# A change to a kernel

A Trainium2 kernel in raw Bass. Each change is traced through the code before it is run; then its result is given, and at the end why.

## The inputs

From the reference program:

~~~python
D_MODEL = 1024
BATCH = 1
SEQ = 256
DEPTH = 1
RNN_WIDTH = 1024
RNN_BLOCKS = 16
RNN_BLOCK_DIM = RNN_WIDTH // RNN_BLOCKS
CONV_WIDTH = 4
LRU_C = 8.0
N_HEADS = 8
HEAD_DIM = 128
ATTN_WIDTH = N_HEADS * HEAD_DIM
ROPE_DIM = HEAD_DIM // 4
ROPE_THETA = 500000.0
MOBA_BLOCK = 256
MOBA_TOPK = 3
Q_CHUNK = 256
N_EXPERTS = 32
TOP_K = 4
D_EXPERT = 1024
SWIGLU_LIMIT = 7.0
SWIGLU_ALPHA = 1.702
EXPERT_ROWS = 256
EPS = 1e-6
NEG = -1e30
kernel_name = 'hybrid_rglru_moba_moe'
_drawn_inputs = setup_inputs
def setup_inputs(seed: int = 0) -> dict:
    key = jax.random.key(seed)
    ks = jax.random.split(key, 21)
    f32 = jnp.float32
    def nrm(k, shape, scale):
        return jax.random.normal(k, shape, f32) * scale
    in_cols = 2 * RNN_WIDTH + 3 * ATTN_WIDTH + 2 * D_MODEL
    u = jax.random.uniform(ks[9], (DEPTH, RNN_WIDTH), f32, minval=0.9, maxval=0.999)
    s_lam = u ** (1.0 / LRU_C)
    return {
        'x': nrm(ks[0], (BATCH, SEQ, D_MODEL), 1.0),
        'norm_mix_g': 1.0 + nrm(ks[1], (DEPTH, D_MODEL), 0.02),
        'w_in': nrm(ks[2], (DEPTH, D_MODEL, in_cols), D_MODEL ** -0.5),
        'conv_w': nrm(ks[3], (DEPTH, CONV_WIDTH, RNN_WIDTH), CONV_WIDTH ** -0.5),
        'conv_b': nrm(ks[4], (DEPTH, RNN_WIDTH), 0.01),
        'lru_wx': nrm(ks[5], (DEPTH, RNN_BLOCKS, RNN_BLOCK_DIM, RNN_BLOCK_DIM), RNN_BLOCK_DIM ** -0.5),
        'lru_bx': nrm(ks[6], (DEPTH, RNN_WIDTH), 0.01),
        'lru_wa': nrm(ks[7], (DEPTH, RNN_BLOCKS, RNN_BLOCK_DIM, RNN_BLOCK_DIM), RNN_BLOCK_DIM ** -0.5),
        'lru_ba': nrm(ks[8], (DEPTH, RNN_WIDTH), 0.01),
        'lru_a_param': jnp.log(s_lam) - jnp.log1p(-s_lam),
        'w_proj_rnn': nrm(ks[10], (DEPTH, RNN_WIDTH, D_MODEL), RNN_WIDTH ** -0.5),
        'w_proj_attn': nrm(ks[11], (DEPTH, ATTN_WIDTH, D_MODEL), ATTN_WIDTH ** -0.5),
        'w_out': nrm(ks[12], (DEPTH, D_MODEL, D_MODEL), D_MODEL ** -0.5),
        'norm_ffn_g': 1.0 + nrm(ks[13], (DEPTH, D_MODEL), 0.02),
        'router_w': nrm(ks[14], (DEPTH, D_MODEL, N_EXPERTS), D_MODEL ** -0.5),
        'router_b': nrm(ks[15], (DEPTH, N_EXPERTS), 0.01),
        'expert_w_gu': nrm(ks[16], (DEPTH, N_EXPERTS, D_MODEL, 2 * D_EXPERT), D_MODEL ** -0.5),
        'expert_b_gu': nrm(ks[17], (DEPTH, N_EXPERTS, 2 * D_EXPERT), 0.01),
        'expert_w_down': nrm(ks[18], (DEPTH, N_EXPERTS, D_EXPERT, D_MODEL), D_EXPERT ** -0.5),
        'expert_b_down': nrm(ks[19], (DEPTH, N_EXPERTS, D_MODEL), 0.01),
        'norm_final_g': 1.0 + nrm(ks[20], (D_MODEL,), 0.02),
    }
def setup_inputs(seed=0):
    import zlib
    import numpy as np
    out = dict(_drawn_inputs(seed))
    spreads = {}
    factors = {'lru_bx': 21.683,
     'lru_ba': 34.255,
     'expert_b_gu': 8.0,
     'expert_b_down': 8.0,
     'norm_final_g': 8.727,
     'router_b': 2.706}
    for name, (base, spread) in spreads.items():
        noise = np.random.default_rng([zlib.crc32(name.encode()), seed]).standard_normal(out[name].shape)
        drawn = base * np.exp(spread * noise) if base else spread * noise
        out[name] = __import__('jax').numpy.asarray(drawn.astype(out[name].dtype))
    for name, factor in factors.items():
        out[name] = (out[name] * factor).astype(out[name].dtype)
    return out
~~~

## The kernel

This version passes the check below. Parts that the changes do not touch are left out, as marked.

~~~python
from contextlib import ExitStack
import numpy as np
import concourse.bass as bass
from concourse import mybir
D = 1024
T = 256
P = 128
KT = D // P
TT = T // P
H = 8
N_E = 32
TOP_K = 4
SLOTS = 64
PASSES = T // SLOTS
PER_PASS = N_E + 1
HALF = D // 2
EPS = 1e-6
# ... lines 18 to 28 stand in the diff
SPLIT = (4, 2)
LAST_ROWS = ((0, 0, 2), (0, 2, 4), (1, 0, 2), (1, 2, 3), (1, 3, 4))
N_BLK = 20
PIECES = 4
# ... lines 33 to 40 left out
def program(nc, x, vecs, rope, w_in, lru_wx, lru_wa, w_proj_rnn, w_proj_attn, w_out,
# ... lines 42 to 47 left out
    with ctx:
        def sb(name, shape, dt=f32):
            return ctx.enter_context(nc.sbuf_tensor(name, shape, dt))
        def sem(name):
            return ctx.enter_context(nc.semaphore(name))
# ... lines 53 to 58 left out
        w_hi = at("w_hi", 32, [P, PIECES, KT, P], f32r)
        w_lo = at("w_lo", 48, [P, PIECES, KT, P], f32r)
        w_hi_rows = at("w_hi_rows", 32, [P, PIECES, 2, 512], f32r)
        w_lo_rows = at("w_lo_rows", 48, [P, PIECES, 2, 512], f32r)
        xc = at("xc", 64, [P, KT, T])
# ... lines 64 to 70 left out
        z_q, z_k = at("z_q", 96, [P, KT, T]), at("z_k", 104, [P, KT, T])
        x_both = at("x_both", 112, [P, 2, KT, T], f32r)
        x_hi, x_lo = x_both[:, 0], x_both[:, 1]
        v_sb = at("v_sb", 184, [P, 4 * D])[:, :].rearrange("p (t c) -> p t c", t=TT)[:, :, 0:D]
        z_x, z_gate = at("z_x", 128, [P, KT, T]), at("z_gate", 136, [P, KT, T])
        z_gr, z_ga = at("z_gr", 144, [P, TT, D]), at("z_ga", 152, [P, TT, D])
        o_lo = at("o_lo", 128, [P, KT, T], f32r)
        xs = at("xs", 168, [P, TT, D])
# ... lines 79 to 85 left out
        x_sb = at("x_sb", 160, [P, TT, D])
        gu = [[at(f"gu{par}_{m}", 96 * par + 32 * m, [P, GU_RUN, 2 * D]) for m in range(2)] for par in range(2)]
        dn = [at(f"dn{r}", kb, [P, DN_RUN, D]) for r, kb in enumerate((64, 80, 203))]
# ... lines 89 to 92 left out
        g1, l1, act_s = (at(n, 168 + 2 * i, [P, 512]) for i, n in enumerate(("g1", "l1", "act_s")))
# ... lines 94 to 101 left out
        y_hold = at("y_hold", 168, [P, 4, HALF])
        squares = at("squares", 160, [P, TT, D], bf16)
        fin = at("fin", 188, [P, TT, D])
        part = [at(f"part{i}", kb, [P, TT, D], bf16) for i, kb in enumerate((160, 164, 192))]
        b4 = at("b4", 196, [P, HALF])
        bdn4, gT4 = at("bdn4", 200, [P, HALF]), at("gT4", 202, [P, T])
# ... lines 108 to 120 left out
        ident = sb("ident", [P, P])
# ... lines 122 to 126 left out
        ss, rstd = stat[:, 0:2], stat[:, 2:4]
# ... lines 128 to 142 left out
        ps = ctx.enter_context(nc.psum_tensor("ps", [P, 8, 512], f32))
        hn_rows = hn[:, :, :].rearrange("q t (k p) -> q t k p", k=KT)
        x_rows = x_sb[:, :, :].rearrange("q t (p k) -> q t k p", k=KT)
# ... lines 146 to 149 left out
        x_landed = [sem(f"x_landed{t}") for t in range(TT)]
        gathered_part, xg_part = sem("gathered_part"), sem("xg_part")
        first_landed, spare_ready = [sem(f"first_landed{i}") for i in range(2)], sem("spare_ready")
        w_landed = [sem(f"w_landed{i}") for i in range(LAND)]
        hi_ready, lo_ready, filled, evicted = sem("hi_ready"), sem("lo_ready"), sem("filled"), sem("evicted")
        summed = sem("summed")
# ... lines 156 to 160 left out
             "vec", "rope", "wx", "wa", "b4", "rw", "rbb", "bdn", "gfin", "out"))
        rot_landed = [sem("rotq_landed"), sem("rotk_landed")]
        consts_ready, pool_step = sem("consts_ready"), sem("pool_step")
# ... lines 164 to 169 stand in the diff
        xc_ready, rope_done = sem("xc_ready"), sem("rope_done")
        gates_filled, gates_read, tanh_done, a_ready = (sem(n) for n in (
            "gates_filled", "gates_read", "tanh_done", "a_ready"))
# ... lines 173 to 216 left out
        def piece(q):
            u, p = q // PIECES, q % PIECES
            if by_row(q):
                return land[u % LAND][:, 2 * p:2 * p + 2, :]
            return land[u % LAND][:, :, p * P:(p + 1) * P]
        def split_to(q, hi):
            p = q % PIECES
            if by_row(q):
                return (w_hi_rows if hi else w_lo_rows)[:, p]
            return (w_hi if hi else w_lo)[:, p]
        block = ctx.enter_context(nc.Block())
        @block.sync
        def _(sp):
            for t in range(TT):
                sp.dma_start(x_sb[:, t, :], x[0, t * P:(t + 1) * P, :]).then_inc(x_landed[t], 16)
# ... lines 232 to 245 left out
            def load_half(row, h, room):
                src = w_dn_rows[ds(row + h * HALF, HALF), :].rearrange("(p j) n -> p j n", p=P)
# ... lines 248 to 264 left out
            for u, src in enumerate(blocks):
                if u >= LAND:
                    sp.wait_ge(lo_ready, PIECES * (u - LAND + 1))
# ... lines 268 to 275 left out
                if u == 1:
                    for q in range(4):
                        sp.dma_start(b4[32 * q:32 * q + 32, :], b_gu[0, :, q * HALF:(q + 1) * HALF]).then_inc(
# ... lines 279 to 288 left out
                if u == 17:
                    sp.wait_ge(filled, 29)
# ... lines 291 to 301 left out
                if u == 16:
                    sp.wait_ge(filled, 28)
                    load_early(1, 1)
            sp.wait_ge(filled, 36)
# ... lines 306 to 309 left out
            for m in range(2):
                sp.wait_ge(lo_ready, 76 + 4 * m)
                load_early(0, m)
            sp.wait_ge(filled, 40)
# ... lines 314 to 359 left out
            src = [w_dn_rows[(N_E - 1) * D + h * HALF:(N_E - 1) * D + (h + 1) * HALF, :].rearrange(
                "(p j) n -> p j n", p=P) for h in range(2)]
            for i, (h, a, b) in enumerate(LAST_ROWS):
# ... lines 363 to 376 left out
            sp.dma_start(out[0, P:2 * P, HALF:D], fin[:, 1, HALF:D]).then_inc(out_landed, 16)
            sp.wait_ge(out_landed, 16 * 3)
        @block.gpsimd
        def _(pool):
# ... lines 381 to 385 left out
            link(pool.memset(ident[:, :], 0.0))
            pool.affine_select(out=ident[:, :], in_=ident[:, :], compare_op=ALU.not_equal, fill=1.0, base=0,
                               pattern=[[-1, P]], channel_multiplier=1).then_inc(consts_ready, 1)
            link(pool.memset(causal[:, :], 0.0))
            link(pool.affine_select(out=causal[:, :], in_=causal[:, :], compare_op=ALU.is_ge, fill=NEG, base=0,
                                    pattern=[[-1, P]], channel_multiplier=1))
            link(pool.memset(ones[:, :], 1.0))
            pool.affine_select(out=tri[:, :], in_=ones[:, :], compare_op=ALU.is_ge, fill=0.0, base=-1,
                               pattern=[[1, P]], channel_multiplier=-1).then_inc(consts_ready, 1)
            link(pool.iota(iota[:, :], pattern=[[1, SLOTS]], base=1, channel_multiplier=0,
                           allow_small_or_imprecise_dtypes=True))
            link(pool.memset(ident4[:, :], 0.0))
            for q in range(4):
                ins = pool.affine_select(out=ident4[:, :], in_=ident4[:, :], compare_op=ALU.not_equal, fill=1.0,
                                         base=-32 * q, pattern=[[-1, N_E + 1]], channel_multiplier=1)
# ... lines 401 to 403 left out
            pool.wait_ge(filled, 2 * N_BLK)
            pool.memset(zrow[:, :], 0.0).then_inc(zrow_ready, 1)
            pool.tensor_copy(ident_b[:, :], ident[:, :]).then_inc(identb_ready, 1)
            pool.wait_ge(rstd2_ready, 1)
            for q in range(4):
                ks = slice(2 * q, 2 * q + 2)
                pool.tensor_scalar(hn_rows[:, 1, ks], x_rows[:, 1, ks], rstd2[:, 1:2], None, ALU.mult).then_inc(hn_part, 1)
        @block.tensor
        def _(pe):
            mm = nc.tensor.matmul
            def keep_clock(bank, n):
                for _ in range(n):
                    mm(ps[:, bank, :], ones[:, :], ones[:, :].unsqueeze(1).to_broadcast([P, 4, P]),
                       start=True, stop=True)
            pe.wait_ge(consts_ready, 1)
# ... lines 419 to 455 stand in the diff
                    p = q % PIECES
                    ks = (2 * p, 2 * p + 1)
                    end = p == PIECES - 1
                    pe.wait_ge(hi_ready, q + 1)
                    if mixing:
                        pe.wait_ge(mixhi_ready, p + 1)
                    def times_hi(t, src):
                        rows = slice(t * P, (t + 1) * P)
                        for k in ks:
                            mm(ps[:, bank + t, :], src[:, k, rows], w_hi_rows[:, p, k % 2, :],
                               start=k == 0 and src is src_hi, stop=False)
                    def times_lo(t):
                        rows = slice(t * P, (t + 1) * P)
                        for k in ks:
                            last = mm(ps[:, bank + t, :], src_hi[:, k, rows], w_lo_rows[:, p, k % 2, :],
                                      start=False, stop=k == KT - 1)
                        return last
                    if mixing:
                        for t in range(TT):
                            times_hi(t, src_hi)
                        pe.wait_ge(mix_ready, p + 1)
                        for t in range(TT):
                            times_hi(t, src_lo)
                        pe.wait_ge(lo_ready, q + 1)
                        for t in range(TT):
                            last = times_lo(t)
                    elif end:
                        for t in range(TT):
                            times_hi(t, src_hi)
                            times_hi(t, src_lo)
                            if t == 0:
                                pe.wait_ge(lo_ready, q + 1)
                            last = times_lo(t)
                            if t == 0 and h >= 32:
                                last.then_inc(first_half, 1)
                    else:
                        for t in range(TT):
                            times_hi(t, src_hi)
                            times_hi(t, src_lo)
                        pe.wait_ge(lo_ready, q + 1)
                        for t in range(TT):
                            last = times_lo(t)
                    if c == 0 and between:
                        between()
                last.then_inc(filled, 1)
            def lru_gates(i):
# ... lines 502 to 507 left out
                for j in range(2):
                    for odd in range(2):
                        rows = slice(64 * odd, 64 * odd + 64)
                        last = mm(ps[:, 4 + i % 2 * 2 + odd, j * T:(j + 1) * T], w_gates[rows, 2 * i + j, :],
# ... lines 512 to 525 stand in the diff
                if i == 0:
                    pe.wait_ge(rope_done, 4)
                    pe.wait_ge(gates_read, KT)
                if i >= 2:
                    pe.wait_ge(negmax_ready, i - 1)
                q, k = z_q[:, i, :], z_k[:, i, :]
                mm(ps[:, 4 + i % 2, 0:P], q[:, 0:P], k[:, 0:P], start=True, stop=True)
                mm(ps[:, 4 + i % 2, P:384], q[:, P:T], k, start=True, stop=True).then_inc(s_filled, 1)
            def transpose_p(i):
# ... lines 535 to 537 left out
                for c in range(3):
                    last = nc.tensor.transpose(ps[:, 6, c * P:(c + 1) * P], s_sb[i % 2][:, c * P:(c + 1) * P],
                                               ident[:, :])
                last.then_inc(pT_filled, 1)
            def times_v(i):
                pe.wait_ge(pT_ready, i + 1)
                if i == 0:
                    pe.wait_ge(evicted, 20)
# ... lines 546 to 549 left out
                mm(o[:, 0:P], v0, pT[i % 2][:, 0:P], start=True, stop=True)
                mm(o[:, P:T], v0, pT[i % 2][:, P:T], start=True, stop=False)
                mm(o[:, P:T], v1, pT[i % 2][:, T:384], start=False, stop=True).then_inc(o_filled, 1)
            for h in range(16, 20):
                if h == 19:
# ... lines 555 to 561 stand in the diff
                if h % 2 == 0:
                    pe.wait_ge(evicted, h - 2)
                by_rows_of(h, h // 2 % 2 * 2, x_hi, x_lo)
# ... lines 565 to 570 left out
            for h in range(28, 32):
                if h % 2 == 0:
                    pe.wait_ge(evicted, h - 2)
# ... lines 574 to 576 left out
            def turn_mix(b):
                pe.wait_ge(mixr_done, 4)
                pe.wait_ge(mixsum_ready, 2 * b + 2)
                for j in (2 * b, 2 * b + 1):
                    for c in range(2):
                        for t in range(TT):
                            last = nc.tensor.transpose(ps[:, j, c * T + t * P:c * T + (t + 1) * P],
                                                       z_ga[:, t, (2 * j + c) * P:(2 * j + c + 1) * P], ident[:, :])
# ... lines 585 to 590 left out
            def transpose_x1(n):
                pe.wait_ge(x1_ready, 2)
                for c in range(2):
                    for t in range(TT):
                        last = nc.tensor.transpose(ps[:, n, c * T + t * P:c * T + (t + 1) * P],
                                                   x_sb[:, t, (2 * n + c) * P:(2 * n + c + 1) * P], ident[:, :])
                last.then_inc(x1T_filled, 1)
            def transpose_rest(t):
                pe.wait_ge(x1_ready, 2 + t + 1)
                for c in range(4):
                    last = nc.tensor.transpose(ps[:, 2 + t, c * P:(c + 1) * P],
                                               x_sb[:, t, (4 + c) * P:(5 + c) * P], ident[:, :])
                last.then_inc(x1T_filled, 1)
            def logits(t, ks):
                for k in ks:
                    last = mm(ps[:, t, 0:N_E], x1T[:, k, t * P:(t + 1) * P], rw[:, k, :],
# ... lines 607 to 624 left out
            def open_y(*ks):
                for k in ks:
                    for t in range(TT):
                        mm(ps[:, 2 * t + k // 4, k % 4 * P:(k % 4 + 1) * P], x1T[:, k, t * P:(t + 1) * P],
                           ident[:, :], start=k in (6, 2), stop=False, is_transpose=True)
            def add_bias(par, start=True):
                for c in range(2):
                    for h in range(2):
                        rows = slice(32 * (2 * c + h), 32 * (2 * c + h) + 32)
                        mm(ps[64 * h:64 * h + 64, 4 + c, :], bsel[par][rows, :], b4[rows, :], start=start, stop=False)
# ... lines 635 to 643 left out
            mm(ps[:, 7, 0:N_E], tri[:, :], maskb[:, 0, :], start=True, stop=True)
            mm(ps[:, 7, N_E:2 * N_E], ones[:, :], maskb[:, 0, :], start=True, stop=False)
            mm(ps[:, 7, N_E:2 * N_E], tri[:, :], maskb[:, 1, :], start=False, stop=True)
            mm(ps[:, 7, 64:96], ones[:, :], maskb[:, 0, :], start=True, stop=False)
            mm(ps[:, 7, 64:96], ones[:, :], maskb[:, 1, :], start=False, stop=True).then_inc(pos_filled, 1)
            open_y(4, 5, 2)
            def gather(buf, bank=6):
                for k in range(KT):
                    for n, (t, q) in enumerate((t, q) for t in range(TT) for q in range(3)):
                        last = mm(ps[:, bank, k * SLOTS:(k + 1) * SLOTS], part[q][:, t, k * P:(k + 1) * P],
                                  sel[buf][:, t, 0:SLOTS], start=n == 0, stop=n == 3 * TT - 1)
                last.then_inc(gathered, 1)
            def gather_row(k):
# ... lines 657 to 661 left out
                to = ps[:, 6 + k % 2, k // 2 * SLOTS + k % 2 * T:(k // 2 + 1) * SLOTS + k % 2 * T]
# ... lines 663 to 837 left out
            def step(E, par, first=False, whole=True, before_whole=True, gained=0, gather_first=False):
# ... lines 839 to 849 left out
                elif not first:
# ... lines 851 to 863 left out
            def last_step():
# ... lines 865 to 873 left out
                for i, (h, a, b) in enumerate(LAST_ROWS):
# ... lines 875 to 887 left out
                for t in range(TT):
                    for h in range(2):
                        rows = slice(64 * h, 64 * h + 64)
                        last = mm(ps[:, 2 * t + h, :], wT[1][rows, t * P:(t + 1) * P].bitcast(f32), y_last[rows, :],
# ... lines 892 to 899 left out
            def spread_gain(h):
                mm(ps[:, 7, :], ident[0:1, 0:1].to_broadcast([1, P]), gfin[0:1, h * HALF:(h + 1) * HALF],
# ... lines 902 to 904 left out
            step(STEPS, 0, first=True, whole=False, before_whole=False, gained=1)
# ... lines 906 to 915 left out
            def again(p):
                pe.wait_ge(held, p)
                for b in range(4):
                    mm(ps[:, b, :], ident[:, :], y_hold[:, b, :], start=True, stop=False)
# ... lines 920 to 924 left out
                for b in range(4):
                    last = mm(ps[:, b, :], zrow[0:1, :], ones[0:1, :].unsqueeze(1).to_broadcast([1, 4, P]),
# ... lines 927 to 929 left out
        @block.scalar
        def _(act):
            A = nc.scalar.activation
# ... lines 933 to 948 stand in the diff
                    act.wait_ge(filled, (q - PIECES) // 2 + 1)
                A(split_to(q, True), piece(q), ACT.Copy).then_inc(hi_ready, 1)
            def evict(h):
                act.wait_ge(filled, h + 1)
# ... lines 953 to 960 stand in the diff
                    for t in range(TT):
                        A(z[:, t, 512 * b:512 * b + 512], ps[:, 2 * b + t, :], ACT.Copy).then_inc(evicted, 1)
            def turn(h):
                if h < 8:
                    evict(h)
                if h + 2 < 2 * N_BLK:
                    split_hi(2 * h + 4)
# ... lines 968 to 979 stand in the diff
            act.wait_ge(absap_ready, 1)
            A(spu, spu, ACT.Exp, scale=-1.0).then_inc(expap_ready, 1)
            def lru_sigmoids(j):
                act.wait_ge(gates_filled, j // 2 + 1)
                b, cols = 4 + j // 2 % 2 * 2, slice(j % 2 * T, j % 2 * T + T)
                low, high = slice(0, 64), slice(64, 128)
                A(sx[low, j, :], ps[low, b, cols], ACT.Sigmoid, bias=vec[low, V_BX, j:j + 1])
                A(sx[high, j, :], ps[high, b + 1, cols], ACT.Sigmoid, bias=vec[high, V_BX, j:j + 1])
                A(sa[low, j, :], ps[high, b, cols], ACT.Sigmoid, bias=vec[high, V_BA, j:j + 1])
# ... lines 989 to 995 stand in the diff
            for h in range(5):
                turn(h)
            A(spare, spare, ACT.Sigmoid)
# ... lines 999 to 1009 left out
            for h in range(11, 13):
                turn(h)
                if h == 11:
                    swap_rope(0, z_q)
# ... lines 1014 to 1018 left out
            A(xc[:, :, :], sa[:, :, :], ACT.Square).then_inc(a2_ready, 1)
            turn(14)
            act.wait_ge(m2_ready, 1)
# ... lines 1022 to 1028 stand in the diff
            A(spare, spare, ACT.Exp)
            turn(18)
            turn(19)
            def exps(i):
                act.wait_ge(negmax_ready, i + 1)
                s = s_sb[i % 2]
                A(s[:, 0:P], s[:, 0:P], ACT.Exp, bias=mx[:, i % 2, 0:1], scale=SCALE, accum_out=sm[:, i % 2, 0:1])
                A(s[:, P:384], s[:, P:384], ACT.Exp, bias=mx[:, i % 2, 1:2], scale=SCALE,
                  accum_out=sm[:, i % 2, 1:2]).then_inc(p_exp, 1)
            def keep_pT(i):
# ... lines 1039 to 1041 left out
                A(pT[i % 2][:, :], ps[:, 6, 0:384], ACT.Copy).then_inc(pT_ready, 1)
            def keep_o(i):
                act.wait_ge(o_filled, i + 1)
                A(o_hi[:, i, :], ps[:, 7, 0:T], ACT.Copy).then_inc(ohi_ready, 1)
            exps(0)
            for i in range(1, H + 1):
                keep_pT(i - 1)
                turn(19 + i)
                if i == 2:
                    act.wait_ge(hg_ready, 1)
                    A(hg_hi[:, :, :], z_gate[:, :, :], ACT.Copy).then_inc(hghi_ready, 1)
# ... lines 1053 to 1056 left out
            act.wait_ge(evicted, 28)
# ... lines 1058 to 1061 left out
            def keep_mix(j):
                act.wait_ge(mixT_filled, j + 1)
                A(mix_hi[:, 2 * j:2 * j + 2, :], ps[:, j, :].rearrange("p (c t) -> p c t", c=2),
                  ACT.Copy).then_inc(mixhi_ready, 1)
# ... lines 1066 to 1074 left out
            def square(n, t, columns):
                A(sq_out[:, t, columns], x_sb[:, t, columns], ACT.Square,
                  accum_out=ss2p[:, t, n:n + 1]).then_inc(ss2_ready, 1)
            def keep_x1T(n):
                act.wait_ge(x1T_filled, n + 1)
                A(x1T[:, 2 * n:2 * n + 2, :], ps[:, n, :].rearrange("p (c t) -> p c t", c=2),
                  ACT.Copy).then_inc(x1T_ready, 1)
            A(spare, spare, ACT.Sqrt)
            for t in range(TT):
                act.wait_ge(x1_ready, t + 1)
                square(0, t, slice(0, 512))
# ... lines 1086 to 1088 left out
            square(1, 0, slice(512, 1024))
            act.wait_ge(x1T_filled, 3)
            A(x1T[:, 4:8, 0:P], ps[:, 2, :].rearrange("p (c t) -> p c t", c=4), ACT.Copy).then_inc(x1T_ready, 1)
            act.wait_ge(x1_ready, 4)
            square(1, 1, slice(512, 1024))
# ... lines 1094 to 1096 left out
            A(hn_rows[:, 0], x_rows[:, 0], ACT.Copy, scale=rstd2[:, 0:1]).then_inc(hn_ready, 1)
# ... lines 1098 to 1101 left out
            for t in range(TT):
                if t == 1:
                    act.wait_ge(hn_part, 4)
                A(part[0][:, t, :], hn[:, t, :], ACT.Copy).then_inc(part0_ready, 1)
            for t in range(TT):
                act.wait_ge(rest_ready, t + 1)
                A(part[1][:, t, :], hn[:, t, :], ACT.Copy).then_inc(part1_ready, 1)
            A(spare, spare, ACT.Sigmoid)
            def keep_weights(E, par, bank):
                act.wait_ge(wT_filled, E + (par + 1))
                A(wT[par][:, :], ps[:, bank, 0:T], ACT.Copy)
                A(gate_sum[:, :], ps[:, bank, T:T + 3], ACT.Copy, accum_out=gcol[:, par:par + 1]).then_inc(wT_ready, 1)
            def keep_y(par, to=y_hi, bank=6):
                A(to[:, :], ps[:, bank, :], ACT.Copy, scale=gcol[:, par:par + 1]).then_inc(yhi_ready, 1)
# ... lines 1116 to 1122 left out
            def keep_gates():
                act.wait_ge(gT_filled, 1)
                A(gT4[:, :], ps[:, 7, 0:T], ACT.Copy).then_inc(gT_ready, 1)
# ... lines 1126 to 1133 left out
            def step(E, par, first=False):
                act.wait_ge(glu_ready, E + (par + 1))
                A(act_s[:, :], g1[:, :], ACT.Sigmoid, scale=ALPHA).then_inc(sig_ready, 1)
                if not first:
# ... lines 1138 to 1141 left out
            def keep_gain(h):
                act.wait_ge(gfin_filled, h + 1)
                A(gfin[:, h * HALF:(h + 1) * HALF], ps[:, 7, :], ACT.Copy).then_inc(gfin_ready, 1)
            keep_gain(0)
            step(STEPS, 0, first=True)
# ... lines 1147 to 1172 left out
            for t in range(TT):
                act.wait_ge(moe_done, t + 1)
                A(squares[:, t, :].rearrange("p (h n) -> p h n", h=2), ps[:, 2 * t:2 * t + 2, :], ACT.Square,
                  accum_out=ss3[:, t:t + 1]).then_inc(ss3_ready, 1)
# ... lines 1177 to 1179 left out
            act.dma_start(out[0, P:2 * P, 0:HALF], fin[:, 1, 0:HALF]).then_inc(out_landed, 16)
        @block.vector
        def _(dve):
# ... lines 1183 to 1188 left out
            def rsqrt_mean(total, r, t, summed, var):
                dve.wait_ge(summed, t + 1)
                V.tensor_scalar(r[:, t:t + 1], total[:, t:t + 1], 1.0 / D, EPS, ALU.mult, ALU.add).then_inc(var, 1)
            def reciprocal_of(r, t, sd):
                dve.wait_ge(sd, t + 1)
# ... lines 1194 to 1204 stand in the diff
                absap_ready, 1)
            def split_lo(q):
# ... lines 1207 to 1220 stand in the diff
            link(V.reciprocal(cpos, cpos))
            link(V.tensor_tensor(spu, spu, cpos, ALU.mult))
            link(V.tensor_tensor(cpos, spu, spu, ALU.mult))
# ... lines 1224 to 1226 left out
            link(V.scalar_tensor_tensor(out=sp2, in0=sp2, scalar=1.0, in1=spu, op0=ALU.add, op1=ALU.mult))
            link(V.tensor_scalar(spu, ap, -1.0, 0.0, ALU.mult, ALU.max))
            link(V.scalar_tensor_tensor(out=sp2, in0=sp2, scalar=2.0, in1=spu, op0=ALU.mult, op1=ALU.add))
# ... lines 1230 to 1239 stand in the diff
                for back in (1, 2, 3):
                    ins = V.scalar_tensor_tensor(out=xc[:, j, back:T], in0=z[:, 0:T - back],
                                                 scalar=vec[:, V_CONVW + 3 - back, j:j + 1], in1=xc[:, j, back:T],
                                                 op0=ALU.mult, op1=ALU.add)
                    if back < 3:
                        link(ins)
                    else:
# ... lines 1247 to 1259 stand in the diff
                js = slice(4 * half, 4 * half + 4)
                V.tensor_tensor(sx[:, js, :], sx[:, js, :], xc[:, js, :], ALU.mult).then_inc(sxc_ready, 1)
            def rotate(i, z, half):
                if half == 0:
                    dve.wait_ge(rot_landed[i], 32)
                heads = slice(4 * half, 4 * half + 4)
# ... lines 1266 to 1269 left out
                V.tensor_tensor(z, z, r, ALU.add).then_inc(rope_done, 1)
            def scan(js):
                for j in js:
# ... lines 1273 to 1284 stand in the diff
            V.tensor_tensor(rw[:, :, :], rw[:, :, :], vec[:, V_GFFN, :].unsqueeze(2).to_broadcast([P, KT, N_E]),
# ... lines 1286 to 1291 stand in the diff
            gate_input(1)
            split_both(13)
            split_both(14)
            dve.wait_ge(rope_landed, 32)
            rotate(0, z_q, 0)
            split_both(15)
            rotate(0, z_q, 1)
            dve.wait_ge(a2_ready, 1)
            V.scalar_tensor_tensor(out=th[:, :, :], in0=xc[:, :, :], scalar=1.0, in1=th[:, :, :],
                                   op0=ALU.add, op1=ALU.mult).then_inc(m2_ready, 1)
            split_both(16)
            split_both(17)
# ... lines 1304 to 1306 left out
            rotate(1, z_k, 0)
            split_both(18)
            rotate(1, z_k, 1)
            split_both(19)
            split_both(20)
            scan(range(4))
            def gate_output():
                dve.wait_ge(gelu_ready, 1)
                V.tensor_tensor(z_gate[:, :, :], z_gate[:, :, :], xc[:, :, :], ALU.mult).then_inc(hg_ready, 1)
            def leave_gated():
                dve.wait_ge(hghi_ready, 1)
                V.tensor_tensor(hg_lo[:, :, :], z_gate[:, :, :], hg_hi[:, :, :].bitcast(f32), ALU.subtract).then_inc(
# ... lines 1319 to 1342 left out
            for i in range(H):
                mask_and_max(i)
                split_both(21 + i)
# ... lines 1346 to 1355 left out
            split_both(21 + H)
            keep_o(H - 1)
            def bank(b):
                return ps[:, b, :].rearrange("p (c t) -> p c t", c=2)
            dve.wait_ge(zsig_ready, 1)
            for b in range(2):
                split_both(30 + 2 * b)
                split_both(31 + 2 * b)
                dve.wait_ge(filled, 28 + 2 * b + 2)
# ... lines 1365 to 1367 left out
            def add_attention(b):
                for t in range(TT):
                    if t == 0:
                        dve.wait_ge(first_half, b + 1)
                    else:
                        dve.wait_ge(filled, 32 + 2 * b + 2)
# ... lines 1374 to 1376 left out
            def leave_mix(j):
                dve.wait_ge(mixhi_ready, j + 1)
                V.tensor_tensor(mix_lo[:, 2 * j:2 * j + 2, :], bank(j), mix_hi[:, 2 * j:2 * j + 2, :].bitcast(f32),
# ... lines 1380 to 1382 left out
            split_both(34)
            add_attention(0)
            split_both(35)
            leave_mix(0)
            leave_mix(1)
            split_both(36)
            add_attention(1)
            split_lo(2 * 37)
# ... lines 1391 to 1394 left out
            dve.wait_ge(filled, 38)
# ... lines 1396 to 1399 left out
            for t in range(TT):
                if t == 0:
                    dve.wait_ge(first_half, 3)
                else:
                    dve.wait_ge(filled, 40)
# ... lines 1405 to 1407 left out
            dve.wait_ge(filled, 40)
# ... lines 1409 to 1524 left out
            def keep_actT(E, par, to=actT):
                dve.wait_ge(actT_filled, E + (par + 1))
                V.tensor_copy(to[:, :, :], ps[:, 7, :].rearrange("p (j s) -> p j s", j=4)).then_inc(actT_ready, 1)
# ... lines 1528 to 1620 left out
~~~

## The check

Each version is built for the chip and then run in the instruction-level simulator with its race detector on. The run must end, and the outputs must be finite and agree with the reference within bounds. A version can fail by a data race, a semaphore race, a deadlock, NaN or inf, wrong values, a read of memory that it has not written, or a refusal by the build. The simulator fills memory that was never written with NaN and refuses most reads of bytes that still belong to an earlier tile.

## Change 1, to the kernel above

~~~diff
--- before.py
+++ after.py
@@ -18,11 +18,10 @@
 NEG = -1e30
 ROPE = 32
 LRU_C = 8.0
-WARM = 36
+WARM = 33
 LIMIT = 7.0
 ALPHA = 1.702
 CONV = 4
-PAIRED = 4
 LAND = 2
 STEPS = 6
 RING = 9
@@ -164,6 +163,7 @@
         iota_ready, zrow_ready, identb_ready = sem("iota_ready"), sem("zrow_ready"), sem("identb_ready")
         bias_ready, dve_step = sem("bias_ready"), sem("dve_step")
         ss_ready, var_ready, sd_ready, xs_ready = (sem(n) for n in ("ss_ready", "var_ready", "sd_ready", "xs_ready"))
+        ss1_ready = sem("ss1_ready")
         xT_filled, xT_ready = sem("xT_filled"), sem("xT_ready")
         xT_hi = sem("xT_hi")
         absap_ready, expap_ready, cc_ready = sem("absap_ready"), sem("expap_ready"), sem("cc_ready")
@@ -419,37 +419,36 @@
             for _ in range(WARM):
                 nc.tensor.transpose(ps[:, 0, 0:P], ident[:, :], ident[:, :])
             for t in range(TT):
-                pe.wait_ge(xs_ready, t + 1)
-                for k in range(KT):
-                    last = nc.tensor.transpose(ps[:, 4 + k // 2, (k % 2) * T + t * P:(k % 2) * T + (t + 1) * P],
-                                               xs[:, t, k * P:(k + 1) * P], ident[:, :])
-                    if t == TT - 1 and k % 2 == 1:
+                for i in range(4):
+                    if i % 2 == 0:
+                        pe.wait_ge(xs_ready, 2 * t + i // 2 + 1)
+                    for k in (i, i + 4):
+                        last = nc.tensor.transpose(ps[:, 4 + i, k // 4 * T + t * P:k // 4 * T + (t + 1) * P],
+                                                   xs[:, t, k * P:(k + 1) * P], ident[:, :])
+                    if t == TT - 1:
                         last.then_inc(xT_filled, 1)
-            def transposed(h, bank, src_hi, src_lo, base=0, first=False):
-                for c in range(2):
-                    b = (2 * h + c) % PIECES
-                    to = ps[:, bank, c * T:(c + 1) * T]
-                    pe.wait_ge(hi_ready, base + (2 * h + c + 1))
-                    for k in range(KT):
-                        if first and c == 0:
-                            pe.wait_ge(xT_ready, k + 1)
-                        mm(to, w_hi[:, b, k, :], src_hi[:, k, :], start=k == 0, stop=False)
-                        mm(to, w_hi[:, b, k, :], src_lo[:, k, :], start=False, stop=False)
-                    pe.wait_ge(lo_ready, base + (2 * h + c + 1))
-                    for k in range(KT):
-                        last = mm(to, w_lo[:, b, k, :], src_hi[:, k, :], start=False, stop=k == KT - 1)
-                last.then_inc(filled, 1)
             def both_at_once(h):
-                for c in range(2):
-                    b = (2 * h + c) % PIECES
-                    bank = h % 2 * 2 + c
+                def times_hi(c):
                     pe.wait_ge(hi_ready, 2 * h + c + 1)
                     for k in range(KT):
-                        mm(ps[:, bank, :], w_hi[:, b, k, :], x_both[:, :, k, :], start=k == 0, stop=False)
+                        if h == 0 and c == 0:
+                            pe.wait_ge(xT_ready, k + 1)
+                        mm(ps[:, h % 2 * 2 + c, :], w_hi[:, (2 * h + c) % PIECES, k, :], x_both[:, :, k, :],
+                           start=k == 0, stop=False)
+                def times_lo(c):
                     pe.wait_ge(lo_ready, 2 * h + c + 1)
                     for k in range(KT):
-                        last = mm(ps[:, bank, T:2 * T], w_lo[:, b, k, :], x_hi[:, k, :], start=False, stop=k == KT - 1)
-                last.then_inc(filled, 1)
+                        last = mm(ps[:, h % 2 * 2 + c, T:2 * T], w_lo[:, (2 * h + c) % PIECES, k, :], x_hi[:, k, :],
+                                  start=False, stop=k == KT - 1)
+                    return last
+                times_hi(0)
+                if h < 2:
+                    times_hi(1)
+                    times_lo(0)
+                else:
+                    times_lo(0)
+                    times_hi(1)
+                times_lo(1).then_inc(filled, 1)
             def by_rows_of(h, bank, src_hi, src_lo, mixing=False, between=None):
                 for c in range(2):
                     q = 2 * h + c
@@ -512,14 +511,9 @@
                                   xc[rows, 2 * i + j, :], start=True, stop=True)
                 last.then_inc(gates_filled, 1)
             for h in range(16):
-                if h < PAIRED:
-                    transposed(h, h, x_hi, x_lo, first=h == 0)
-                else:
-                    if h < PAIRED + 2:
-                        pe.wait_ge(evicted, 2 * (h - PAIRED) + 2)
-                    else:
-                        pe.wait_ge(summed, h - PAIRED - 1)
-                    both_at_once(h)
+                if h >= 2:
+                    pe.wait_ge(summed, h - 1)
+                both_at_once(h)
                 if 5 <= h < 9:
                     lru_gates(h - 5)
             def scores(i):
@@ -555,7 +549,7 @@
                     scores(0)
                     scores(1)
                 if h % 2 == 0:
-                    pe.wait_ge(summed, h // 2 + 3)
+                    pe.wait_ge(summed, h // 2 + 7)
                 by_rows_of(h, h // 2 % 2 * 2, x_hi, x_lo)
             for i in range(H):
                 h = 20 + i
@@ -933,16 +927,17 @@
             act.dma_start(vec[:, :, :], vecs.rearrange("p (n k) -> p n k", n=N_VEC)).then_inc(vec_landed, 16)
             act.wait_ge(spare_ready, 1)
             A(spare, spare, ACT.Sqrt)
+            act.wait_ge(x_landed[0], 16)
+            A(xc[:, 0:4, :], x_sb[:, 0, :].rearrange("p (c t) -> p c t", c=4), ACT.Square,
+              accum_out=ss[:, 0:1]).then_inc(ss_ready, 1)
             for t in range(TT):
-                act.wait_ge(x_landed[t], 16)
-                A(xc[:, 4 * t:4 * t + 4, :], x_sb[:, t, :].rearrange("p (c t) -> p c t", c=4), ACT.Square,
-                  accum_out=ss[:, t:t + 1]).then_inc(ss_ready, 1)
-                act.wait_ge(ss_ready, t + 1)
+                act.wait_ge((ss_ready, ss1_ready)[t], 1)
                 A(rstd[:, t:t + 1], ss[:, t:t + 1], ACT.Sqrt, scale=1.0 / D, bias=eps).then_inc(sd_ready, 1)
             def split_hi(q):
                 u = q // PIECES
-                if q < 2:
-                    act.wait_ge(first_landed[q], 16)
+                if q == 1:
+                    act.wait_ge(first_landed[1], 16)
+                    act.wait_ge(hi_ready, 1)
                 if q == 2 or q > 2 and q % PIECES == 0:
                     act.wait_ge(w_landed[u % LAND], 16 * (u // LAND + 1))
                 if q >= PIECES:
@@ -953,8 +948,7 @@
                 if h < 16:
                     z = (z_x, z_gate, z_q, z_k)[h // 4]
                     b = h % 2 * 2
-                    y = ps[:, h, :].rearrange("p (c t) -> p c t", c=2) if h < PAIRED else ps[:, b:b + 2, 0:T]
-                    A(z[:, 2 * (h % 4):2 * (h % 4) + 2, :], y, ACT.Copy).then_inc(evicted, 1)
+                    A(z[:, 2 * (h % 4):2 * (h % 4) + 2, :], ps[:, b:b + 2, 0:T], ACT.Copy).then_inc(evicted, 1)
                 elif h % 2 == 1:
                     b = h // 2 % 2
                     z = (v_sb, z_gr, z_ga)[h // 4 - 4]
@@ -968,12 +962,13 @@
                     split_hi(2 * h + 5)
                 if 8 <= h < 28:
                     evict(h)
-            split_hi(0)
             act.wait_ge(vec_landed, 16)
             for k in range(KT):
-                if k % 2 == 0:
-                    act.wait_ge(xT_filled, k // 2 + 1)
-                A(x_hi[:, k, :], ps[:, 4 + k // 2, (k % 2) * T:(k % 2 + 1) * T], ACT.Copy,
+                if k < 4:
+                    act.wait_ge(xT_filled, k + 1)
+                else:
+                    act.wait_ge(xT_ready, k - 3)
+                A(x_hi[:, k, :], ps[:, 4 + k % 4, k // 4 * T:(k // 4 + 1) * T], ACT.Copy,
                   scale=vec[:, V_GMIX, k:k + 1]).then_inc(xT_hi, 1)
             for q in range(1, PIECES):
                 split_hi(q)
@@ -989,7 +984,7 @@
                 A(sa[high, j, :], ps[low, b + 1, cols], ACT.Sigmoid, bias=vec[low, V_BA, j:j + 1]).then_inc(
                     gates_read, 1)
             def swap_rope(i, z):
-                act.wait_ge(summed, 8 + 4 * i)
+                act.wait_ge(summed, 12 + 4 * i)
                 for half in range(2):
                     act.dma_start(rot[i][16 * half:16 * half + 16, :, :],
                                   z[16 * (1 - half):16 * (1 - half) + 16, :, :]).then_inc(rot_landed[i], 16)
@@ -1022,7 +1017,7 @@
             A(th[:, :, :], th[:, :, :], ACT.Sqrt).then_inc(mult_ready, 1)
             turn(15)
             swap_rope(1, z_k)
-            act.wait_ge(summed, 4)
+            act.wait_ge(summed, 8)
             A(z_gate[:, :, :], z_gate[:, :, :], ACT.Gelu_apprx_tanh).then_inc(gelu_ready, 1)
             turn(16)
             turn(17)
@@ -1194,11 +1189,21 @@
                 link(V.reciprocal(r[:, t:t + 1], r[:, t:t + 1]))
             V.memset(eps, EPS)
             V.memset(spare, 1.0).then_inc(spare_ready, 1)
+            dve.wait_ge(x_landed[1], 16)
+            V.scalar_tensor_tensor(out=xc[:, 4:8, :].rearrange("p c t -> p (c t)"), in0=x_sb[:, 1, :], scalar=1.0,
+                                   in1=x_sb[:, 1, :], op0=ALU.mult, op1=ALU.mult,
+                                   accum_out=ss[:, 1:2]).then_inc(ss1_ready, 1)
             for t in range(TT):
                 dve.wait_ge(sd_ready, t + 1)
                 V.reciprocal(rstd[:, t:t + 1], rstd[:, t:t + 1]).then_inc(var_ready, 1)
                 dve.wait_ge(var_ready, t + 1)
-                V.tensor_scalar(xs[:, t, :], x_sb[:, t, :], rstd[:, t:t + 1], None, ALU.mult).then_inc(xs_ready, 1)
+                to, of = (z[:, t, :].rearrange("p (h c) -> p h c", h=2) for z in (xs, x_sb))
+                for h in range(2):
+                    columns = slice(256 * h, 256 * h + 256)
+                    V.tensor_scalar(to[:, :, columns], of[:, :, columns], rstd[:, t:t + 1], None,
+                                    ALU.mult).then_inc(xs_ready, 1)
+            dve.wait_ge(first_landed[0], 16)
+            V.tensor_copy(split_to(0, True), piece(0)).then_inc(hi_ready, 1)
             dve.wait_ge(vec_landed, 16)
             ap = vec[:, V_AP, :]
             V.scalar_tensor_tensor(out=spu, in0=ap, scalar=-1.0, in1=ap, op0=ALU.mult, op1=ALU.max).then_inc(
@@ -1207,14 +1212,12 @@
                 dve.wait_ge(hi_ready, q + 1)
                 V.tensor_tensor(split_to(q, False), piece(q), split_to(q, True).bitcast(f32), ALU.subtract).then_inc(
                     lo_ready, 1)
-            split_lo(0)
             for k in range(KT):
-                if k % 2 == 0:
-                    dve.wait_ge(xT_hi, k + 2)
-                V.scalar_tensor_tensor(out=x_lo[:, k, :], in0=ps[:, 4 + k // 2, (k % 2) * T:(k % 2 + 1) * T],
+                dve.wait_ge(xT_hi, k + 1)
+                V.scalar_tensor_tensor(out=x_lo[:, k, :], in0=ps[:, 4 + k % 4, k // 4 * T:(k // 4 + 1) * T],
                                        scalar=vec[:, V_GMIX, k:k + 1], in1=x_hi[:, k, :].bitcast(f32),
                                        op0=ALU.mult, op1=ALU.subtract).then_inc(xT_ready, 1)
-            for q in range(1, PIECES):
+            for q in range(PIECES):
                 split_lo(q)
             dve.wait_ge(expap_ready, 1)
             link(V.tensor_scalar(cpos, spu, 2.0, None, ALU.add))
@@ -1230,10 +1233,10 @@
             V.tensor_scalar(cpos, sp2, LRU_C, None, ALU.mult)
             V.tensor_scalar(cneg, sp2, -LRU_C, None, ALU.mult).then_inc(cc_ready, 1)
             def conv(j):
-                if j % 2 == 0:
-                    dve.wait_ge(evicted, j // 2 + 1)
-                    if j == 0:
-                        dve.wait_ge(ss_ready, TT)
+                if j == 0:
+                    dve.wait_ge(ss_ready, 1)
+                    dve.wait_ge(ss1_ready, 1)
+                dve.wait_ge(summed, j // 2 + 1)
                 z = z_x[:, j, :]
                 link(V.tensor_scalar(xc[:, j, :], z, vec[:, V_CONVW + 3, j:j + 1], vec[:, V_CONVB, j:j + 1],
                                      ALU.mult, ALU.add))
@@ -1247,13 +1250,13 @@
                         ins.then_inc(xc_ready, 1)
             def add_rest(h):
                 dve.wait_ge(evicted, h + 1)
-                z = (z_gate, z_q, z_k)[h // 4 - 1][:, 2 * (h % 4):2 * (h % 4) + 2, :]
+                z = (z_x, z_gate, z_q, z_k)[h // 4][:, 2 * (h % 4):2 * (h % 4) + 2, :]
                 b = h % 2 * 2
                 V.tensor_tensor(z, z, ps[:, b:b + 2, T:2 * T], ALU.add).then_inc(summed, 1)
             def split_both(h):
                 split_lo(2 * h)
                 split_lo(2 * h + 1)
-                if PAIRED + 2 <= h < 18:
+                if h < 18:
                     add_rest(h - 2)
             def gate_input(half):
                 dve.wait_ge(gates_read, 4 * half + 4)
@@ -1273,12 +1276,10 @@
                     ins = V.tensor_tensor_scan(out=xc[:, j, :], data0=sa[:, j, :], data1=sx[:, j, :], initial=0.0,
                                                op0=ALU.mult, op1=ALU.add)
                 link(ins)
-            for h in range(2, 6):
-                split_lo(2 * h)
-                conv(2 * (h - 2))
-                split_lo(2 * h + 1)
-                conv(2 * (h - 2) + 1)
-            split_both(6)
+            for h, js in enumerate(((0,), (1,), (2, 3), (4,), (5,)), start=2):
+                split_both(h)
+                for j in js:
+                    conv(j)
             V.memset(gates[:, :, :], 0.0)
             V.memset(pos[:, :, :], 0.0).then_inc(bias_ready, 1)
             dve.wait_ge(rw_landed, 16)
@@ -1286,6 +1287,8 @@
                             ALU.mult).then_inc(rw_scaled, 1)
             for h in range(7, 11):
                 split_both(h)
+                if h < 9:
+                    conv(h - 1)
             gate_input(0)
             split_both(11)
             split_both(12)
~~~

### Trace

1. The hunks in order.
 - `WARM` goes from 36 to 33 and `PAIRED` is removed.
 - Semaphore `ss1_ready` is added.
 - PE: the x transposes are regrouped over banks 4 to 7, with `xs_ready` now counted to 4. `transposed` is removed, and `both_at_once` now runs h 0 to 15 in banks 0 to 3.
 - PE: the wait is `summed` h-1 for h >= 2, and h//2+7 for the row blocks.
 - ACT: it squares only row tile 0. `split_hi(0)` is removed, and q 1 waits on `hi_ready`. `evict`, the x_hi reads and the three `summed` counts change.
 - DVE: it squares tile 1, writes xs in four pieces and copies `w_hi` piece 0. x_lo bank indices, `conv`, `add_rest`, `split_both` and the order of the loops change.

2. Statistics. DVE waits `x_landed[1]` 16, then writes xc[:, 4:8] and `ss[:, 1:2]` and increments `ss1_ready`. ACT waits `x_landed[0]` and writes xc[:, 0:4] and `ss[:, 0:1]`. The halves are disjoint. `act.wait_ge((ss_ready, ss1_ready)[t], 1)` precedes each read of ss. Could DVE and ACT block each other? DVE's first wait is for a DMA, and ACT's t=1 Sqrt needs only that DVE instruction, so no cycle exists. The operands are both SBUF at the same start partition, with 1024 elements in and 1024 out. The printed code does not show the reduction used by `accum_out` on this instruction; both ops are spent on the elements, so a sum is the natural reading. A small doubt remains here.

3. xs pieces. Each write takes `to[:, :, columns]` of a two-by-512 view: h=0 is columns 0:256 and 512:768, which are k 0, 1, 4, 5; h=1 is k 2, 3, 6, 7. PE waits 2t + i//2 + 1: at t=0, i=0 that is 1 and covers k 0, 4, 1, 5; at i=2 it is 2 and covers k 2, 6, 3, 7; at t=1 the values are 3 and 4. DVE reads x_sb[:, 0] only after `sd_ready` 1, which follows ACT's wait on `x_landed[0]`; tile 1 it waited for itself. Every read is covered.

4. Transposes against readers. k goes to bank 4+k%4, columns k//4*256 + t*128. `xT_filled` reaches i+1 after the last write of bank 4+i. ACT at k=0..3 waits k+1 and reads 4+k, columns 0:256. At k=4 it waits `xT_ready` 1, meaning DVE has finished k=0 in bank 4; at k=7, `xT_ready` 4 frees bank 7. DVE at k waits `xT_hi` k+1, so ACT has left that bank. The PSUM page of the Trainium skill says that even two readers of one bank and quadrant collide; these waits keep ACT and DVE on different banks at every trip. The gate matmuls later use banks 4 to 7, after PE's wait for `xT_ready` 8. No collision is left.

5. `hi_ready` with two incrementing engines. DVE does `V.tensor_copy(split_to(0, True), piece(0)).then_inc(hi_ready, 1)` after `first_landed[0]`. Could ACT's q=1 increment meet the wait for 1? ACT executes `act.wait_ge(hi_ready, 1)` before q=1, so count 1 is DVE's alone and 2 onward are ACT's. The destination is f32r, the type x_lo already takes from DVE. Piece 0 is at rows `w_hi[:, 0]`, the same bytes as before. This is ordered.

6. Start-up deadlock. DVE's order is xs, copy, `absap_ready`, the eight x_lo, then `split_lo` 0..3. ACT's order is the eight x_hi, `split_hi` 1..3, then Exp on `absap_ready`. ACT k=4 needs DVE k=0, which needs ACT k=0. DVE's lo splits need ACT's q 1 to 3, which need only loads and `hi_ready` 1. DVE's later `expap_ready` comes after all of these on ACT. PE h=0 takes `xT_ready` 1..8, `hi_ready` 1 then 2, and `lo_ready` 1 then 2. The chain runs forward.

7. `both_at_once` at h=0: times_hi(0) writes bank 0 over 512 columns with start at k=0; times_hi(1) does bank 1; the lo products add into columns 256:512 of each. Interleaving is across separate banks, so no start clears an open group. For h>=2 the order is hi 0, lo 0, hi 1, lo 1, with `filled` on the last. Bank reuse: h=2 waits `summed` 1, which is add_rest(0) done on banks 0 and 1, itself after `evicted` 1. h=15 waits 14, which is add_rest(13) in banks 2 and 3. Row block h=16 waits 15, covering h=14 in banks 0 and 1; h=18 waits 16, covering h=15. All agree.

8. Circular wait at steady state? PE h waits on add_rest(h-2), placed in `split_both(h)` after `split_lo(2h+1)`, which needs `hi_ready` 2h+2 from ACT `turn(h-2)`. That turn's splits wait `filled` (2h+1-4)//2+1 = h-1, so only h-2 is needed. At h=2: filled 1, evict(0), q 4 and 5, lo 4 and 5, add_rest(0), summed 1. At h=10: filled 9, splits, then evict(8). It moves. `w_lo` piece reuse is covered because hi q=4 followed `filled` 1.

9. `conv`. The loop gives h=2:(0), 3:(1), 4:(2,3), 5:(4), 6:(5), then h=7:6 and h=8:7; all eight occur once. Waits `summed` j//2+1: conv(0) needs 1 and has 1; conv(3) needs 2 and has 3; conv(5) needs 3 and has 5; conv(7) needs 4 and has 7. The scratch halves of xc are protected by both `ss_ready` 1 and `ss1_ready` 1 at j=0.

10. Later conv against the gates. PE runs lru_gates(0..3) after h=5..8; their waits are left out. If gate i needs conv(2i+1), gate 2 needs conv(5) after split_both(6), which needs `turn(4)`; h=7 itself needs `turn(5)`. Gate 3 needs conv(7) after split_both(8), which needs `turn(6)`; h=8 needs `turn(7)`. So PE already requires later ACT turns than conv does, and moving conv adds no cycle. `gate_input(0)` follows split_both(10), past all conv.

11. Shifted counts. `summed` now includes h 0 to 3. z_gate is complete at 8, z_q at 12, z_k at 16; the waits are 8, 12 and 16. `split_both` with h<18 runs add_rest 0..15 exactly. swap_rope(0) follows `turn(11)`, and split_both(13) needs hi through 27, which is 2*11+5. Any wait on `summed` in left-out lines is not shown.

12. Weighing. Every printed count, bank and buffer closes. The riskiest new access is ACT's read of the upper half of banks 4 to 7 beside DVE, closed by `act.wait_ge(xT_ready, k - 3)`; next is the second incrementer of `hi_ready`, closed by `act.wait_ge(hi_ready, 1)`. The residual doubts are the accumulator operand and unseen uses of `summed`. The forecast is a pass.

Verdict before the run: it passes the check (chance of passing: 88 in 100).

### Result

The version passed the check.

## Why change 1 passed

A near version failed with a data race:

~~~text
PsumBankConflict: PSUM bank conflict (core 0): DVE READ(ps) and the earlier Activation READ(ps) both use PSUM bank 4, partitions 0-31, and nothing orders them: the earlier instruction is Activation instruction #7 and engine DVE is only synchronized with Activation instructions through #6.
Prior Instruction I-4445 : ACT Activation out=[dt.float32r@x_both_68_set+256:[[4096, 128], [1, 256]]] in=[dt.float32@ps_set+2304:[[4096, 128], [1, 256]], 0, dt.float32@vec_set+1:[[88, 128], [1, 1]], 0] func=ActivationFunctionType.Copy  update:S[xT_hi]++1
[cut]
~~~

From that version to this one (the hunks that bear on the fault; one other is left out):

~~~diff
--- before.py
+++ after.py
@@ -420,10 +420,11 @@
                 nc.tensor.transpose(ps[:, 0, 0:P], ident[:, :], ident[:, :])
             for t in range(TT):
-                for k in range(KT):
-                    if k % 4 == 0:
-                        pe.wait_ge(xs_ready, 2 * t + k // 4 + 1)
-                    last = nc.tensor.transpose(ps[:, 4 + k // 2, (k % 2) * T + t * P:(k % 2) * T + (t + 1) * P],
-                                               xs[:, t, k * P:(k + 1) * P], ident[:, :])
-                    if t == TT - 1 and k % 2 == 1:
+                for i in range(4):
+                    if i % 2 == 0:
+                        pe.wait_ge(xs_ready, 2 * t + i // 2 + 1)
+                    for k in (i, i + 4):
+                        last = nc.tensor.transpose(ps[:, 4 + i, k // 4 * T + t * P:k // 4 * T + (t + 1) * P],
+                                                   xs[:, t, k * P:(k + 1) * P], ident[:, :])
+                    if t == TT - 1:
                         last.then_inc(xT_filled, 1)
             def both_at_once(h):
@@ -964,7 +965,9 @@
             act.wait_ge(vec_landed, 16)
             for k in range(KT):
-                if k % 2 == 0:
-                    act.wait_ge(xT_filled, k // 2 + 1)
-                A(x_hi[:, k, :], ps[:, 4 + k // 2, (k % 2) * T:(k % 2 + 1) * T], ACT.Copy,
+                if k < 4:
+                    act.wait_ge(xT_filled, k + 1)
+                else:
+                    act.wait_ge(xT_ready, k - 3)
+                A(x_hi[:, k, :], ps[:, 4 + k % 4, k // 4 * T:(k // 4 + 1) * T], ACT.Copy,
                   scale=vec[:, V_GMIX, k:k + 1]).then_inc(xT_hi, 1)
             for q in range(1, PIECES):
@@ -1211,5 +1215,5 @@
             for k in range(KT):
                 dve.wait_ge(xT_hi, k + 1)
-                V.scalar_tensor_tensor(out=x_lo[:, k, :], in0=ps[:, 4 + k // 2, (k % 2) * T:(k % 2 + 1) * T],
+                V.scalar_tensor_tensor(out=x_lo[:, k, :], in0=ps[:, 4 + k % 4, k // 4 * T:(k // 4 + 1) * T],
                                        scalar=vec[:, V_GMIX, k:k + 1], in1=x_hi[:, k, :].bitcast(f32),
                                        op0=ALU.mult, op1=ALU.subtract).then_inc(xT_ready, 1)
~~~

The tightest place is the reading of banks 4 to 7, where ACT makes `x_hi` and DVE subtracts from the same PSUM data. The deciding rule is the message's and the PSUM page's: two engines may not read one bank and quadrant unless something orders them.

In the near version, `4 + k // 2` put k=0 and k=1 both in bank 4. The ACT read in the message, `ps_set+2304`, is 4 × 512 + 256, so it is k=1. DVE's wait there is `xT_hi, k + 1`, so its k=0 read may start while ACT still reads k=1. The DVE access is likely that k=0 read, since the message is cut. In the kernel before the change, `dve.wait_ge(xT_hi, k + 2)` on even k held DVE until ACT had finished the pair.

The passing version keeps the early DVE start but moves the data to `4 + k % 4`. ACT's next three reads then fall in other banks, and at k=4 to 7 `act.wait_ge(xT_ready, k - 3)` holds ACT until DVE has left that bank. PE fills both halves of bank 4+i before its `xT_filled` increment. Two engines incrementing `hi_ready` stays safe through `act.wait_ge(hi_ready, 1)`.

The trace in hindsight. The forecast was right. Step 4 decided it: it names the reader-against-reader conflict and the waits that close it.

Step 10 is false at "h=8 needs turn(7)". PE at h=8 needs pieces 16 and 17, and 2h+4 and 2h+5 give those at `turn(6)`, the same turn that conv(7) needs. So "later ACT turns" fails for gate 3. No cycle results, since `evict(6)` stands before those splits.

Step 10 also rested on the left-out waits of `lru_gates`, step 11 on unseen uses of `summed`, and step 2 on a guess about `accum_out`. The pass settles those doubts in the simulator only; the chip was not run.

To carry over. When a wait between two engines reading PSUM is loosened to start the second reader sooner, work out which bank each engine reads at every trip, and check that a wait separates any two reads that share one.
